# A change to a kernel

A Trainium2 kernel in raw Bass. Each change is traced through the code before it is run; then its result is given, and at the end why.

## The inputs

From the reference program:

~~~python
D_MODEL = 1024
BATCH = 1
SEQ = 512
DEPTH = 2
N_META = 16
HG_HEADS = 8
HG_KDIM = 128
HG_VDIM = 128
HG_WIDTH = HG_HEADS * HG_VDIM
HG_QK_WIDTH = HG_HEADS * HG_KDIM
CHUNK = 16
AT_HEADS = 8
AT_HEAD_DIM = 64
AT_WIDTH = AT_HEADS * 2 * AT_HEAD_DIM
MIX_WIDTH = HG_WIDTH + AT_WIDTH
Q_BLOCK = 128
ROPE_THETA = 10000.0
NORM_EPS = 1e-6
F_FLOOR = 1e-30
IN_COLS = (HG_QK_WIDTH, HG_QK_WIDTH, HG_QK_WIDTH, HG_WIDTH, HG_WIDTH,
           AT_WIDTH, AT_WIDTH, AT_WIDTH, AT_WIDTH)
IN_WIDTH = 9216
kernel_name = "hymba_hgrn2_diffattn_encoder"
_drawn_inputs = setup_inputs
def setup_inputs(seed: int = 0) -> dict:
    key = jax.random.key(seed)
    ks = jax.random.split(key, 10)
    f32 = jnp.float32
    return {
        "x": jax.random.normal(ks[0], (BATCH, SEQ, D_MODEL), f32),
        "meta_tokens": jax.random.normal(ks[1], (N_META, D_MODEL), f32),
        "norm_g": 1.0 + 0.02 * jax.random.normal(ks[2], (DEPTH, D_MODEL), f32),
        "w_in": jax.random.normal(ks[3], (DEPTH, D_MODEL, IN_WIDTH), f32) * D_MODEL ** -0.5,
        "hg_lb_logits": jax.random.normal(ks[4], (DEPTH, 2, HG_QK_WIDTH), f32),
        "hg_norm_g": 1.0 + 0.02 * jax.random.normal(ks[5], (DEPTH, HG_VDIM), f32),
        "diff_lambda": 0.1 * jax.random.normal(ks[6], (DEPTH, 4, AT_HEAD_DIM), f32),
        "diff_subln_g": 1.0 + 0.02 * jax.random.normal(ks[7], (DEPTH, 2 * AT_HEAD_DIM), f32),
        "w_out": jax.random.normal(ks[8], (DEPTH, MIX_WIDTH, D_MODEL), f32) * MIX_WIDTH ** -0.5,
        "final_norm_g": 1.0 + 0.02 * jax.random.normal(ks[9], (D_MODEL,), f32),
    }
def setup_inputs(seed=0):
    import zlib
    import numpy as np
    out = dict(_drawn_inputs(seed))
    spreads = {}
    factors = {'hg_norm_g': 4.737, 'diff_subln_g': 6.23, 'final_norm_g': 2.855}
    for name, (base, spread) in spreads.items():
        noise = np.random.default_rng([zlib.crc32(name.encode()), seed]).standard_normal(out[name].shape)
        drawn = base * np.exp(spread * noise) if base else spread * noise
        out[name] = jnp.asarray(drawn.astype(out[name].dtype))
    for name, factor in factors.items():
        out[name] = (out[name] * factor).astype(out[name].dtype)
    return out
~~~

## The kernel

This version passes the check below. Parts that the changes do not touch are left out, as marked.

~~~python
import math
from contextlib import ExitStack
import concourse.bass as bass
import numpy as np
from concourse import mybir
P = 128
DEPTH = 2
D_MODEL = 1024
N_META = 16
SEQ = 512
T = N_META + SEQ
HALF = T // 2
HG_HEADS = 8
AT_HEADS = 8
AT_HEAD_DIM = 64
HEADS = HG_HEADS + AT_HEADS
KT = D_MODEL // P
IN_TILES = 9216 // P
OUT_TILES = D_MODEL // P
NORM_EPS = 1e-6
# ... lines 21 to 26 stand in the diff
AT_TILES = ("aq", "ak", "av", "ag")
LAST = DEPTH - 1
SCALED = ("zf", "zb", "q", "v", "g", "av", "ag")
REAL_ONLY = ("q", "g", "aq", "ag", "outA", "outB", "outC")
STAGE_USE = {"zf": 0, "zb": 1, "g": 2, "aq": 0, "ak": 1, "ag": 2}
TOTALS_AT = {}
# ... lines 33 to 36 left out
TOTALS = _at
EARLY_TILES = 4
EARLY_K = KT - 1
def layer_units():
    units = []
    for c in range(HEADS):
        units += [(what, c, i, c - 1) for i, what in enumerate(HG_TILES if c < HG_HEADS else AT_TILES)]
# ... lines 44 to 49 left out
UNITS = layer_units()
LAYER_UNITS = len(UNITS)
FIRST_UNIT = {c: next(i for i, u in enumerate(UNITS) if u[1] == c and u[0] != "outA") for c in range(HEADS)}
# ... lines 53 to 61 left out
HG_STEPS = LEVELS + 5
# ... lines 63 to 73 left out
STACK_AFTER = {FIRST_UNIT[c] + (12 if c == HG_HEADS + 1 else 6): c - HG_HEADS for c in range(HG_HEADS, HEADS)}
def steps_of(c):
    return HG_STEPS if c < HG_HEADS else AT_STEPS
def mix_step(c):
    return HG_STEPS - 2 if c < HG_HEADS else 2 if c == HG_HEADS else 3
# ... lines 79 to 114 left out
def units_after(c, s):
    earlier, now = pieces_by(c, s - 2), pieces_by(c, s - 1)
    last = {i: at for at, (i, k) in enumerate(fed_pieces(c)) if k == pieces_per_unit(c) - 1}
    return [i for i, at in last.items() if earlier <= at < now]
# ... lines 119 to 128 left out
def gated_by(l, what, c):
    at = l * (3 * HG_HEADS + AT_HEADS)
    if what == "ag":
        return at + 3 * HG_HEADS + c - HG_HEADS + 1
    return at + 3 * c + STAGE_USE[what] + 1
def units_left(c):
    return units_after(c, steps_of(c)) if c >= 0 else ()
def landed():
    steps = {}
    for c in range(HEADS):
        for s in range(steps_of(c) + 1):
            for i in units_after(c, s):
                steps[i] = HG_STEPS * c + s
    return steps
LANDED = landed()
def raised():
    steps, taken = {}, set()
    for i, at in sorted(LANDED.items()):
        while at in taken:
            at += 1
        steps[i] = at
        taken.add(at)
    return steps
RAISED = raised()
def late_by(c, s, steps):
    return [i for i in LANDED if LANDED[i] + steps.get(UNITS[i][0], steps["any"]) == HG_STEPS * c + s]
def units_taken(c, s):
    return late_by(c, s, {"av": 0 if c == HG_HEADS else 1, "any": 0})
def units_gated(c, s):
    return [i for i in late_by(c, s, {"any": 1}) if UNITS[i][0] in ("zf", "zb", "g", "ag")]
def units_raised(c, s):
    return [i for i in RAISED if RAISED[i] == HG_STEPS * c + s]
def units_cut(c, s):
    return [i for i in RAISED if RAISED[i] + 1 == HG_STEPS * c + s]
def units_followed(c, s):
    wide = c == HG_HEADS
    return late_by(c, s, {"ak": 2 if wide else 1, "ag": 2 if wide else 3, "outA": 0, "outB": 0, "any": 2})
def split_turn(c, i):
# ... lines 167 to 172 stand in the diff
    f32r = mybir.dt.float32r
    i32 = mybir.dt.int32
# ... lines 175 to 182 stand in the diff
            return ctx.enter_context(nc.sbuf_tensor(name, shape, dt))
        def sem(name):
            return ctx.enter_context(nc.semaphore(name))
# ... lines 186 to 190 left out
        w_raw = sb("w_raw", [P, N_RAW, KT, P])
        w_hi = sb("w_hi", [P, N_CUT, KT, P], f32r)
        w_lo = sb("w_lo", [P, N_CUT, KT, P], f32r)
        masks = sb("masks", [P, LEVELS - 1, P], i32)
        ident = sb("ident", [P, P])
        ones = sb("ones", [P, P])
        cos_sin = sb("cos_sin", [P, 2, T])
        g_in = sb("g_in", [P, DEPTH, KT])
        g_final = sb("g_final", [P, KT])
        g_hg = sb("g_hg", [P, DEPTH])
        g_at = sb("g_at", [P, DEPTH])
        lb = sb("lb", [P, DEPTH, 2 * HG_HEADS])
        one_minus_lb = sb("one_minus_lb", [P, DEPTH, 2 * HG_HEADS])
        lb_work = sb("lb_work", [P, 4, 2 * HG_HEADS])
        lam_sum = sb("lam_sum", [P, DEPTH, 2])
        lam = sb("lam", [P, DEPTH])
# ... lines 207 to 218 left out
        q_stack = sb("q_stack", [P, 2, T], f32r)
        k_stack = sb("k_stack", [P, 2, T], f32r)
        k_low = sb("k_low", [P, 2, T], f32r)
# ... lines 222 to 228 stand in the diff
        state_b = sb("state_b", [P, N_CHUNKS, P])
        lam_in = state_f[:, :, :].rearrange("p a (b d) -> p a b d", b=2)
        lam_prod = state_b[:, 0:DEPTH, :].rearrange("p a (b d) -> p (a b) d", b=2)
        score = sb("score", [P, N_CHUNKS, P])
# ... lines 233 to 248 left out
        pair = ctx.enter_context(nc.psum_tensor("pair", [P, 2, 512], f32))
        far = ctx.enter_context(nc.psum_tensor("far", [P, 2, 512], f32))
        main, meta = far[:, 0, :], far[:, 1, :]
# ... lines 252 to 254 left out
        x_in = [sem(f"x_in{k}") for k in range(KT)]
        gain_in = sem("gain_in")
        raw_in = [sem(f"raw_in{i}") for i in range(N_RAW)]
# ... lines 258 to 263 left out
        evacuated = [sem(f"evacuated{i}") for i in range(2)]
# ... lines 265 to 271 left out
        near_done = sem("near_done")
        near_read = sem("near_read")
        k_copied = sem("k_copied")
        q_copied = sem("q_copied")
# ... lines 276 to 281 stand in the diff
        k_ready = sem("k_ready")
        kv_done = sem("kv_done")
        states_ready = sem("states_ready")
        o_done = sem("o_done")
        sq_ready = sem("sq_ready")
        o_taken = sem("o_taken")
# ... lines 288 to 335 left out
        def wait_tile(eng, n, k):
            tile = tile_order(n)[k]
            if n == 0:
                eng.wait_ge(x_in[tile], 16)
            elif tile < EARLY_TILES - 1:
                eng.wait_ge(last_added, (n - 1) * (EARLY_TILES - 1) + tile + 1)
            else:
                t = (n - 1) * LAYER_UNITS + (OUT_C if tile == EARLY_TILES - 1 else unit_of(tile))
                eng.wait_ge(evacuated[t % 2], evac_count(t))
# ... lines 345 to 347 left out
        def chunk(c):
            return slice(N_META + c * P, N_META + (c + 1) * P)
        def evac_count(t):
            return t // 2 + 1
        def result(t):
            return pair if t % LAYER_UNITS == THIRD_UNIT else proj[t % 2]
        def last_out(l, j):
            own = proj[(l * LAYER_UNITS + OUT_C) % 2]
            if l == LAST:
                return (pair, own)[j % 2][:, j // 2:j // 2 + 1, :]
            return (pair, own, far, pair)[j][:, :, :]
# ... lines 359 to 377 left out
        def normed(n):
            return slice(N_META if n == DEPTH else 0, T)
# ... lines 380 to 385 left out
        last_unit = DEPTH * LAYER_UNITS - 1
        def turned_out(j, half):
            other = 1 - last_unit % 2
            return ((pair[:, 0, :], pair[:, 1, :]), (main[:, :], proj[other][:, 1, :]),
                    (proj[other][:, 0, :], proj[1 - other][:, 0, :]), (pair[:, 0, :], pair[:, 1, :]))[j][half]
# ... lines 391 to 394 left out
        def halves_of(c, first, m, cols_at, n):
            at = ops[:, c % 2, first, cols_at:cols_at + n]
            return bass.AP(tensor=at.tensor, offset=at.offset,
                           ap=[[8 * T, P], [2 * m, n // (2 * m)], [T + m, 2], [1, m]])
        def moved_halves(c, first, m):
            at = 0 if m < N_META else N_META
            whole = halves_of(c, first, m, at, T - at)
            part, blocks, half, one = whole.ap
            return bass.AP(tensor=whole.tensor, offset=whole.offset, ap=[part, half, blocks, one])
        def own_dots():
            at = dots[:, 0, :]
            return bass.AP(tensor=at.tensor, offset=at.offset, ap=[at.ap[0], [2, T // 2], [T + 1, 2]])
        def next_dots():
            at = dots[:, 0, :]
            return bass.AP(tensor=at.tensor, offset=at.offset + 1, ap=[at.ap[0], [2, T // 2], [T - 1, 2]])
        def products_done(g, lv):
            return g * PRODUCTS + lv - 1
        def facing_totals(m, first):
            at = gate_f[:, :, 0:T] if m == 1 else totals[:, :, TOTALS_AT[m]:TOTALS]
            skip = 1 if m == N_META else 0
            n_pairs = (T if m < N_META else SEQ) // (2 * m)
            across = at.ap[1][0]
# ... lines 417 to 422 stand in the diff
            def stack_other(a):
                sp.wait_ge(stack_lo, 4 * a + 2)
                for comp, rows in enumerate(comps):
                    sp.dma_start(q_stack[comps[1 - comp], comp, :].bitcast(f32), gate_f[rows, 2, :])\
                        .then_inc(stacked, 16)
                sp.wait_ge(stack_hi, 4 * (a + 1))
# ... lines 429 to 437 stand in the diff
                if u == N_RAW:
                    for dst, src in ((ident[:, :], identity), (lb[:, :, :], lb_logits), (g_hg[:, :], hg_gain),
                                     (g_at[:, :], at_gain), (g_final[:, :], final_g),
                                     (lam_in[:, :, :, :], lambdas)):
                        sp.dma_start(dst, src).then_inc(consts_in, 16)
                if u == N_RAW + 1:
                    sp.dma_start(masks[:, :, :], level_masks).then_inc(masks_in, 16)
                    sp.dma_start(cos_sin[:, :, :], rope).then_inc(tables_in, 16)
                if u == LAYER_UNITS:
                    sp.wait_ge(stage_read, 3 * HEADS)
                    sp.dma_start(cos_sin[:, :, :], rope).then_inc(tables_in, 16)
                if u >= N_RAW:
                    sp.wait_ge(lo_cut, u - N_RAW + 1)
# ... lines 451 to 456 stand in the diff
                sp.dma_start(out_t[j], rows_out(j)).then_inc(out_stored, 16)
            sp.wait_ge(out_stored, 16 * N_CHUNKS)
        @block.gpsimd
        def _(pool):
# ... lines 461 to 466 left out
            pool.memset(cols[:, 7, :], 0.0).then_inc(pads_set, 1)
# ... lines 468 to 485 left out
            for l in range(DEPTH):
# ... lines 487 to 493 left out
        def _(act):
            own = [0]
            first_squares = [0]
            def step(ins):
                own[0] += 1
                ins.then_inc(act_step, 1)
                return own[0]
            def cut_high(u):
                act.wait_ge(raw_in[u % N_RAW], 16 * (u // N_RAW + 1))
                if u >= N_CUT:
                    act.wait_ge(unit_done, u - N_CUT + 1)
                act.activation(w_hi[:, u % N_CUT, :, :], w_raw[:, u % N_RAW, :, :], ACT.Copy)\
# ... lines 506 to 512 left out
            def cut_u_high(l, k):
                tile = tile_order(l)[k]
                if k == 0 and l > 0:
                    act.wait_ge(unit_done, (l - 1) * LAYER_UNITS + OUT_B)
# ... lines 517 to 519 left out
                act.activation(u_hi[:, tile, :], h[:, tile, :], ACT.Copy, scale=g_in[:, l, tile:tile + 1])\
# ... lines 521 to 525 left out
            def gain_out(k):
                tile = tile_order(DEPTH)[k]
                if k == 0:
                    act.wait_ge(stage_read, 3 * HEADS * DEPTH)
                wait_tile(act, DEPTH, k)
                act.activation(gained_out(tile), h[:, tile, N_META:T], ACT.Copy, scale=g_final[:, tile:tile + 1])\
                    .then_inc(gained, 1)
            def square_half(b):
                act.wait_ge(half_added, b + 1)
                if b == 0:
                    act.wait_ge(h_sq_added, DEPTH * (KT - 2) + KT - 4)
                tile = tile_order(DEPTH)[KT - 1]
                act.activation(decay[:, (KT - 1) % 4, h_half(b)], h[:, tile, h_half(b)], ACT.Square)\
                    .then_inc(half_squared, 1)
            def root_rows(j):
# ... lines 541 to 543 left out
                act.activation(rows_rms[:, j:j + 1], meta[:, j:j + 1], ACT.Sqrt,
                               bias=rows_base[:, j:j + 1]).then_inc(root_ready, 1)
            def scale_rows(j):
                act.wait_ge(rows_inv, j // 2 + 1)
                act.wait_ge(out_turned, 2 * j + 1)
                act.activation(rows_out(j)[:, 0, :], turned_out(j, 0), ACT.Copy, scale=rows_rms[:, j:j + 1])\
# ... lines 550 to 552 left out
            def raise_next(t):
                if t + N_CUT < DEPTH * LAYER_UNITS:
                    cut_high(t + N_CUT)
            def evacuate(l, i):
                what, c, j, _ = UNITS[i]
                t = l * LAYER_UNITS + i
                if what in ("aq", "ak"):
# ... lines 560 to 563 left out
                    act.activation(rows_of(l, what, stage[:, use % 2, 0, :]), grown(l, what, proj[t % 2]), ACT.Copy,
                                   scale=AT_HEAD_DIM ** -0.5 if what == "aq" else 1.0)\
                        .then_inc(evacuated[t % 2], 1)
            def gate(l, i):
                what, c, _, _ = UNITS[i]
                t = l * LAYER_UNITS + i
                use = (l * HEADS + c) * 3 + STAGE_USE[what]
                a, b = (stage[:, use % 2, x, tokens(l, what)] for x in range(2))
                if what in ("zf", "zb"):
                    d = 0 if what == "zf" else 1
                    row = d * HG_HEADS + c
                    act.wait_ge(evacuated[t % 2], evac_count(t))
# ... lines 576 to 582 left out
                    act.activation(ops[:, c % 2, (KF, KB)[d], :], b, ACT.Copy,
                                   scale=one_minus_lb[:, l, row:row + 1]).then_inc(k_scaled, 1)
                elif what in ("g", "ag"):
                    act.wait_ge(evacuated[t % 2], evac_count(t))
                    if what == "g":
                        act.activation(a, b, ACT.Sigmoid).then_inc(gated, 1)
                    else:
# ... lines 590 to 596 stand in the diff
                chunks = query_chunks(n // HEADS)
                for j in range(chunks):
                    rows = P if j < N_CHUNKS else N_META
                    ins = act.activation(o_rows[0:rows, j, :], o_rows[0:rows, j, :], ACT.Copy,
# ... lines 601 to 605 left out
            def copy_first_level(g):
# ... lines 607 to 609 left out
                act.activation(score[:, :, :], pair[:, 0, :].rearrange("p (c n) -> p c n", c=N_CHUNKS),
                               ACT.Copy).then_inc(level_read, 1)
            def raise_dots(g):
                act.wait_ge(dots_ready, 2 * (g + 1))
                act.activation(dots_hi[:, :, :], dots, ACT.Copy).then_inc(dots_raised, 1)
            def copy_keys(g, c, lv):
# ... lines 616 to 621 left out
                act.activation(dst, halves_of(c, KF, m, first, T - first), ACT.Copy).then_inc(k_copied, 1)
            def copy_queries(g, c, lv):
# ... lines 624 to 629 left out
                act.activation(dst, halves_of(c, QB, m, first, T - first), ACT.Copy).then_inc(q_copied, 1)
            def hgrn(l, c, s):
# ... lines 632 to 641 left out
                if s == TURN_KEYS:
                    copy_v(n)
                    act.wait_ge(k_turned, 2 * g + 1)
                    act.activation(cols[:, 0:4, :], pair[:, 0, :].rearrange("p (c n) -> p c n", c=4),
                                   ACT.Copy).then_inc(k_ready, 1)
                if s == TURN_KEYS + 1:
                    act.wait_ge(k_turned, 2 * g + 2)
                    step(act.activation(cols[:, 4:7, :],
                                        pair[:, 1, 0:3 * P].rearrange("p (c n) -> p c n", c=3), ACT.Copy))
                    act.activation(cols[0:N_META, 7, :], meta[0:N_META, 0:P], ACT.Copy)\
                        .then_inc(k_ready, 1)
                if s == HG_STEPS - 1:
# ... lines 654 to 657 left out
                    ins = act.activation(o_rows[:, 0:N_CHUNKS, :],
                                         main[:, :].rearrange("p (c n) -> p c n", c=4), ACT.Copy)
                    if chunks > N_CHUNKS:
                        step(ins)
                        ins = act.activation(o_rows[0:N_META, N_CHUNKS, :], meta[0:N_META, 0:P], ACT.Copy)
                    ins.then_inc(o_taken, 1)
                    act.wait_ge(o_taken, n + 1)
                    for j in range(chunks):
                        rows = P if j < N_CHUNKS else N_META
                        ins = act.activation(cols[0:rows, j, :], o_rows[0:rows, j, :], ACT.Square,
# ... lines 668 to 672 left out
            def copy_turned(a, j, chunks_before):
                rows = P if j < 4 else N_META
                act.wait_ge(p_turned, chunks_before + j + 1)
                step(act.activation(cols[:, 0:4, 0:rows],
                                    main[:, :].rearrange("p (c n) -> p c n", c=4)[:, :, 0:rows],
                                    ACT.Copy))
                act.activation(cols[0:N_META, 4, 0:rows], meta[0:N_META, 0:rows], ACT.Copy)\
                    .then_inc(pt_ready, 1)
            def attend(l, c, s):
# ... lines 682 to 696 left out
                if comp == 0 and 2 <= i < 2 + chunks:
# ... lines 698 to 704 left out
                    act.activation(o_rows[0:rows, j, :], meta[0:rows, 0:P], ACT.Copy, scale=inv)\
                        .then_inc(pv_read if j < chunks - 1 else o_taken, 1)
                    if j < chunks - 1:
                        act.wait_ge(pv_read, before(a, 4, AT_HEADS) + j + 1)
                    else:
                        act.wait_ge(o_taken, n + 1)
# ... lines 711 to 725 left out
            def round_mixed(l, c):
                n = l * HEADS + c
                if c >= HG_HEADS:
                    act.wait_ge(unit_done, l * LAYER_UNITS + OUT_A_END)
                act.wait_ge(mixed, n + 1)
                ts = tokens(l, "outA")
                act.activation(mix_hi[:, c % 8, ts], mixed_t[:, ts], ACT.Copy).then_inc(mix_hi_ready, 1)
# ... lines 733 to 805 left out
        def _(dve):
            own = [0]
            def step(ins):
                own[0] += 1
                ins.then_inc(dve_step, 1)
                return own[0]
# ... lines 812 to 843 left out
            def prepare_gains():
                dve.wait_ge(lb_exp, 2)
                for l in range(DEPTH):
# ... lines 847 to 856 left out
            def cut_low(u):
                dve.wait_ge(hi_cut, u + 1)
                dve.tensor_tensor(w_lo[:, u % N_CUT, :, :], w_raw[:, u % N_RAW, :, :],
                                  w_hi[:, u % N_CUT, :, :].bitcast(f32), ALU.subtract).then_inc(lo_cut, 1)
            def cut_after(l, units):
                for i in units:
                    if l * LAYER_UNITS + i + N_CUT < DEPTH * LAYER_UNITS:
                        cut_low(l * LAYER_UNITS + i + N_CUT)
# ... lines 865 to 874 left out
            def cut_u_low(l, k):
# ... lines 876 to 878 left out
                dve.scalar_tensor_tensor(u_lo[:, tile, :], h[:, tile, :], g_in[:, l, tile:tile + 1],
# ... lines 880 to 887 left out
            def evacuate(l, i):
# ... lines 889 to 891 left out
                t = l * LAYER_UNITS + i
# ... lines 893 to 908 left out
                else:
                    if l * HEADS + c > 0:
                        dve.wait_ge(v_turned, l * HEADS + c)
# ... lines 912 to 917 stand in the diff
                else:
                    dve.wait_ge(unit_done, last_unit + 1)
                tile = tile_order(DEPTH)[KT - 1]
                dve.tensor_tensor(h[:, tile, h_half(b)], h[:, tile, h_half(b)],
                                  proj[last_unit % 2][:, b, 0:SEQ // 2], ALU.add).then_inc(half_added, 1)
            def gain_half(b):
                tile = tile_order(DEPTH)[KT - 1]
# ... lines 925 to 927 left out
            def base_rows():
                dve.wait_ge(squares_summed, 1)
                dve.tensor_scalar(rows_base[:, :], main[:, 0:N_CHUNKS], D_MODEL * NORM_EPS, None, ALU.add)\
                    .then_inc(base_ready, 1)
            def invert_rows(b):
                dve.wait_ge(root_ready, DEPTH + 2 * (b + 1))
# ... lines 934 to 939 left out
            def follow(l, i):
                what, c, j, _ = UNITS[i]
                t = l * LAYER_UNITS + i
                n = l * HEADS + c
                if what in ("outA", "outB"):
                    dve.wait_ge(unit_done, t + 1)
                    sums = rows_of(l, what, h[:, j, :])
                    dve.tensor_tensor(sums, sums, grown(l, what, proj[t % 2]), ALU.add)\
                        .then_inc(evacuated[t % 2], 1)
# ... lines 949 to 951 left out
                if what == "outC":
                    for tile in range(EARLY_TILES):
                        first = l * LAYER_UNITS + unit_of(tile)
                        dve.wait_ge(evacuated[first % 2], evac_count(first))
# ... lines 956 to 960 left out
                        dve.tensor_tensor(sums, sums, grown(l, what, last_out(l, tile)), ALU.add)\
                            .then_inc(last_added if tile < EARLY_TILES - 1 else evacuated[t % 2], 1)
# ... lines 963 to 965 left out
                if what in ("aq", "ak"):
                    dve.wait_ge(evacuated[t % 2], evac_count(t))
# ... lines 968 to 1006 left out
            def copy_level(g, lv):
# ... lines 1008 to 1015 left out
                dve.copy_predicated(score[:, :, :], mask, src).then_inc(level_read, 1)
# ... lines 1017 to 1043 left out
            def start_operands(l, c):
# ... lines 1045 to 1052 left out
                dve.wait_ge(evacuated[t % 2], evac_count(t))
# ... lines 1054 to 1088 left out
            def chain_back(g):
# ... lines 1090 to 1093 left out
                at = TOTALS_AT[P]
# ... lines 1095 to 1099 left out
            def chain_forward(g):
                dve.wait_ge(kv_done, 2 * g + 2)
                w = step(dve.tensor_copy(state_f[:, 0, :], pair[:, 1, 0:P]))
                at = TOTALS_AT[P]
# ... lines 1104 to 1177 left out
            def row_max(a, i, comp):
                rows = P if i < 4 else N_META
                dve.wait_ge(s_done, 2 * before(a, 5, AT_HEADS) + 2 * i + comp + 1)
                dve.tensor_reduce(neg_max[0:rows, i % 2, comp:comp + 1], pair[0:rows, :, both],
# ... lines 1182 to 1209 left out
            dve.wait_ge(gain_in, 16)
            after(step(dve.tensor_scalar(g_in[:, :, :], g_in[:, :, :], math.sqrt(D_MODEL), None, ALU.mult)))
# ... lines 1212 to 1219 left out
            for u in range(2, N_CUT):
                cut_low(u)
            for l in range(DEPTH):
                invert_roots(l)
                for i in range(len(HG_TILES)):
# ... lines 1225 to 1228 left out
                        evacuate(l, 1)
                        prepare_lower_bounds()
                    if 1 <= i <= 2:
# ... lines 1232 to 1237 stand in the diff
                        for i in ahead:
                            follow(l, i)
                        if c == HG_HEADS:
                            cut_after(l, units_cut(c, s))
                        (hgrn if c < HG_HEADS else attend)(l, c, s)
                        if c == 0 and s == 1:
                            follow(l, len(HG_TILES) - 1)
# ... lines 1245 to 1247 left out
                            finish_turn(l, i)
                        for i in range(2):
                            if s == low_steps(l, c)[i] and HG_HEADS <= c + 1 < HEADS:
# ... lines 1251 to 1256 stand in the diff
                        if c != HG_HEADS:
                            cut_after(l, units_cut(c, s))
                scale_output(l * HEADS + HEADS - 1)
# ... lines 1260 to 1269 left out
                for i in range(OUT_C, LAYER_UNITS - (l == LAST)):
# ... lines 1271 to 1277 left out
            add_squares(DEPTH, KT - 2)
# ... lines 1279 to 1290 left out
        def _(pe):
            def piece(l, i, k):
                what, c, j, _ = UNITS[i]
                t = l * LAYER_UNITS + i
                if k == 0:
                    pe.wait_ge(lo_cut, t + 1)
                    if i == THIRD_UNIT:
                        if l > 0:
                            before_it = (l - 1) * LAYER_UNITS + OUT_C
                            pe.wait_ge(evacuated[before_it % 2], evac_count(before_it))
                    elif t >= 2:
                        pe.wait_ge(evacuated[t % 2], evac_count(t - 2))
# ... lines 1303 to 1312 left out
                wh, wl = w_hi[:, t % N_CUT, tile, :], w_lo[:, t % N_CUT, tile, :]
# ... lines 1314 to 1320 left out
            def last_piece(l, tile):
                t = l * LAYER_UNITS + OUT_C
                if tile == 0:
                    pe.wait_ge(lo_cut, t + 1)
                elif tile == 1:
                    pe.wait_ge(evacuated[t % 2], evac_count(t - 2))
                elif tile == EARLY_TILES - 1 and l < LAST:
                    pe.wait_ge(last_added, l * (EARLY_TILES - 1) + 1)
                wh, wl = w_hi[:, t % N_CUT, tile, :], w_lo[:, t % N_CUT, tile, :]
# ... lines 1330 to 1347 left out
            def warm_up():
                pe.wait_ge(ones_set, 1)
                for _ in range(WARM_UP):
                    pe.matmul(main[:, 0:P], ones[:, :], ones[:, :], start=True, stop=True)
            def half_piece(b, k):
                t = last_unit
                if b == k == 0:
                    pe.wait_ge(lo_cut, t + 1)
                    pe.wait_ge(evacuated[t % 2], evac_count(t - 2))
                wh, wl = w_hi[:, t % N_CUT, k, :], w_lo[:, t % N_CUT, k, :]
# ... lines 1358 to 1362 left out
            def sum_squared():
                pe.wait_ge(h_sq_added, (DEPTH + 1) * (KT - 2))
                for j in range(N_CHUNKS):
                    ins = pe.matmul(main[:, j:j + 1], sq[:, chunk(j)], ones[:, 0:1], start=True, stop=True)
                ins.then_inc(squares_summed, 1)
            def sum_last(b):
                pe.wait_ge(half_squared, b + 1)
                if b == 1:
                    pe.wait_ge(root_ready, DEPTH + 2)
                for j in range(2 * b, 2 * b + 2):
                    ins = pe.matmul(meta[:, j:j + 1], decay[:, (KT - 1) % 4, chunk(j)], ones[:, 0:1],
                                    start=True, stop=True)
                ins.then_inc(last_summed, 1)
            def turn_rows(j, halves_now=(0, 1)):
                for half in halves_now:
# ... lines 1378 to 1383 left out
                    if j == 2 and half == 0:
                        pe.wait_ge(evacuated[(last_unit - 1) % 2], evac_count(last_unit - 1))
                    if j == 3:
                        pe.wait_ge(out_by_dve if half else out_by_act, 1)
                    for tile in range(4 * half, 4 * half + 4):
                        at = (tile - 4 * half) * P
                        ins = pe.transpose(turned_out(j, half)[:, at:at + P],
                                           gained_out(tile)[:, j * P:(j + 1) * P], ident[:, :])
                    ins.then_inc(out_turned, 1)
            def turn_v(l, c):
                if l == 0 and c == 0:
                    pe.wait_ge(consts_in, 16 * 6)
                t = l * LAYER_UNITS + FIRST_UNIT[c] + (3 if c < HG_HEADS else 2)
# ... lines 1397 to 1404 stand in the diff
                    pe.wait_ge(parity_set, 1)
                if n > 0:
                    pe.wait_ge(o_taken, n)
                if n > 0 and n % HEADS == 0:
                    pe.wait_ge(mixed, n)
                pe.wait_ge(dots_cut, g + 1)
                for part, x in enumerate((dots_hi, dots_lo)):
                    for row in range(2):
                        first, last = part + row == 0, part + row == 2
                        if l < LAST:
                            pe.matmul(meta[0:N_META, N_META:2 * N_META], parity[:, row, 0:N_META],
                                      x[:, row, 0:N_META], start=first, stop=last)
                        ins = pe.matmul(main[:, :], parity[:, row, :], x[:, row, N_META:T],
                                        start=first, stop=last)
                ins.then_inc(near_done, 1)
            def level(l, g, c, lv):
# ... lines 1421 to 1424 left out
                if lv < META_LEVELS and l < LAST:
                    pe.matmul(meta[0:N_META, lv * N_META:(lv + 1) * N_META], k_level[:, lv % 2, 0:N_META],
                              q_level[:, lv % 2, 0:N_META], start=True, stop=True)
                for j in range(N_CHUNKS):
                    ins = pe.matmul(pair[:, lv % 2, j * P:(j + 1) * P], k_level[:, lv % 2, chunk(j)],
                                    q_level[:, lv % 2, chunk(j)], start=True, stop=True)
                ins.then_inc(level_done, 1)
            def turn_main(n):
                pe.wait_ge(o_scaled, n + 1)
                for j in range(N_CHUNKS):
                    ins = pe.transpose(main[:, j * P:(j + 1) * P], o_rows[:, j, :], ident[:, :])
                ins.then_inc(o_turned, 1)
            def turn_meta(n):
                if n // HEADS == LAST:
                    return
                pe.transpose(meta[:, 0:P], o_rows[:, N_CHUNKS, :], ident[:, :])\
                    .then_inc(o_turned, 1)
            def hgrn(l, c, s):
                n, g = l * HEADS + c, l * HG_HEADS + c
                if 3 <= s <= LEVELS:
                    if s == 3:
                        if n > 0:
                            pe.wait_ge(o_taken, n)
# ... lines 1448 to 1457 left out
                elif s == TURN_KEYS:
                    pe.wait_ge(k_widened, (g + 1) * TURNS)
                    pe.wait_ge(level_read, products_done(g, LEVELS - 2))
                    for j in range(N_CHUNKS):
                        ins = pe.transpose(pair[:, 0, j * P:(j + 1) * P], ops[:, c % 2, KB, chunk(j)],
                                           ident[:, :])
# ... lines 1464 to 1467 left out
                elif s == TURN_KEYS + 1:
                    pe.wait_ge(level_read, products_done(g, LEVELS - 1))
                    for j in range(N_CHUNKS - 1):
                        pe.transpose(pair[:, 1, j * P:(j + 1) * P], ops[:, c % 2, KF, chunk(j)], ident[:, :])
# ... lines 1472 to 1479 stand in the diff
                    pe.wait_ge(k_ready, 2 * g + 2)
# ... lines 1481 to 1487 stand in the diff
                elif s == HG_STEPS - 1:
                    pe.wait_ge(states_ready, g + 1)
                    if c > 0:
# ... lines 1491 to 1497 stand in the diff
                            pe.matmul(out, ops[:, c % 2, QB, chunk(j)], state_b[:, j + 1, :],
                                      start=False, stop=True)
                        else:
                            ins = done
                    if l < LAST:
                        out = meta[:, 0:P]
# ... lines 1504 to 1506 left out
            def attend(l, c, s):
# ... lines 1508 to 1515 left out
                if i < chunks:
                    rows = P if i < 4 else N_META
                    cs = chunk(i) if i < 4 else slice(0, N_META)
                    if s > 0:
                        pe.wait_ge(exp_done, 2 * chunks_before + s)
                    for b, keys in enumerate(halves):
                        pe.matmul(pair[0:rows, b, both], q_stack[:, comp, cs], k_stack[:, comp, keys],
                                  start=True, stop=False)
                        ins = pe.matmul(pair[0:rows, b, both], q_stack[:, comp, cs], k_low[:, comp, keys],
# ... lines 1525 to 1529 left out
                    pe.wait_ge(v_ready, n + 1)
                    turn_main(n - 1)
                    turn_meta(n - 1)
# ... lines 1533 to 1540 stand in the diff
                if comp == 1 and 1 <= i < 1 + chunks:
                    j = i - 1
                    rows = P if j < 4 else N_META
                    if j == 0:
# ... lines 1545 to 1549 left out
                    for kk in range(4):
                        pe.transpose(main[:, kk * P:kk * P + rows], p[:, chunk(kk)], ident[0:rows, 0:rows])
                    pe.transpose(meta[0:N_META, 0:rows], p[:, 0:N_META], ident[0:rows, 0:rows])\
                        .then_inc(p_turned, 1)
            for l in range(DEPTH):
                if l == 0:
                    warm_up()
                for i in range(len(HG_TILES)):
# ... lines 1558 to 1561 left out
                for c in range(HEADS):
                    for s in range(steps_of(c)):
# ... lines 1564 to 1567 left out
                pe.wait_ge(o_taken, (l + 1) * HEADS)
# ... lines 1569 to 1578 left out
                for i in range(OUT_C + 1, LAYER_UNITS - (l == LAST)):
# ... lines 1580 to 1596 left out
def packed_weights(w_in, w_out):
    units = np.empty((DEPTH * LAYER_UNITS, P, KT, P), w_in.dtype)
    turn = np.arange(P).reshape(2, 2, 32).transpose(0, 2, 1).reshape(P)
    group = {"q": 0, "zf": 1, "zb": 2, "v": 3, "g": 4, "aq": 5, "ak": 6, "av": 7, "ag": 8}
    for l in range(DEPTH):
        for i, (what, c, j, _) in enumerate(UNITS):
# ... lines 1603 to 1607 left out
            else:
                at = group[what] * D_MODEL + (c % HG_HEADS) * P
                tile = w_in[l][:, at:at + P]
                if what in ("aq", "ak"):
                    tile = tile[:, turn]
            units[l * LAYER_UNITS + i] = tile.reshape(KT, P, P).transpose(1, 0, 2)
    return units
def constants():
# ... lines 1616 to 1624 left out
    pair = (row % AT_HEAD_DIM) // 2
    rope[:, 0] = np.cos(ang)[pair]
    rope[:, 1] = np.sin(ang)[pair] * np.where(row % 2 == 0, -1.0, 1.0)[:, None]
    return masks, np.eye(P, dtype=np.float32), rope
def kernel(x, meta_tokens, norm_g, w_in, hg_lb_logits, hg_norm_g, diff_lambda, diff_subln_g,
# ... lines 1630 to 1632 left out
    x, meta_tokens, norm_g, w_in, w_out = (np.asarray(a) for a in (x, meta_tokens, norm_g, w_in, w_out))
# ... lines 1634 to 1659 left out
~~~

## The check

Each version is built for the chip and then run in the instruction-level simulator with its race detector on. The run must end, and the outputs must be finite and agree with the reference within bounds. A version can fail by a data race, a semaphore race, a deadlock, NaN or inf, wrong values, a read of memory that it has not written, or a refusal by the build. The simulator fills memory that was never written with NaN and refuses most reads of bytes that still belong to an earlier tile.

## Change 1, to the kernel above

~~~diff
--- before.py
+++ after.py
@@ -21,6 +21,10 @@
 F_FLOOR = 1e-30
 ROPE_THETA = 10000.0
 N_CHUNKS = SEQ // P
+N_RAW = 2
+N_CUT = 3
+BLOCK = 32
+N_BLOCKS = P // BLOCK
 LEVELS = 8
 META_LEVELS = 5
 HG_TILES = ("zf", "zb", "q", "v", "g")
@@ -167,6 +171,18 @@
     return c == HG_HEADS or c > HG_HEADS + 1 and UNITS[i][0] == "ak"
 def turns_finished(c, s):
     return [i for i in units_followed(c, s - 1) if UNITS[i][0] in ("aq", "ak") and split_turn(c + 1, i)]
+def value_unit(c):
+    return FIRST_UNIT[c] + (3 if c < HG_HEADS else 2)
+def values_taken(c):
+    return LANDED[value_unit(c)] + (1 if c > HG_HEADS else 0)
+LAYER_STEPS = HEADS * HG_STEPS + 2
+def load_step(u):
+    l, i = divmod(u - N_RAW - N_CUT, LAYER_UNITS)
+    if i < len(HG_TILES):
+        return l * LAYER_STEPS - 1
+    if i in RAISED:
+        return l * LAYER_STEPS + min(RAISED[i] + 1, HEADS * HG_STEPS)
+    return l * LAYER_STEPS + HEADS * HG_STEPS
 def encoder_trunk(nc, x_t, w_units, norm_g, lb_logits, hg_gain, lambdas, at_gain, final_g,
                   level_masks, identity, rope, out_t):
     f32 = mybir.dt.float32
@@ -175,8 +191,6 @@
     ALU = mybir.AluOpType
     ACT = mybir.ActivationFunctionType
     X = mybir.AxisListType.X
-    N_RAW = 2
-    N_CUT = 3
     ctx = ExitStack()
     with ctx:
         def sb(name, shape, dt=f32):
@@ -222,7 +236,9 @@
         gates = sb("gates", [P, 2, T])
         dots_hi, dots_lo = q_stack, k_stack
         v_t = sb("v_t", [P, T])
-        v_main = sb("v_main", [P, N_CHUNKS, P])
+        v_blocks = sb("v_blocks", [P, N_CHUNKS * P])
+        v_rows = sb("v_rows", [P, N_BLOCKS, N_CHUNKS, BLOCK])
+        v_scratch = nc.dram_tensor("v_scratch", (P, N_BLOCKS, N_CHUNKS * BLOCK), f32, kind="Internal").ap()
         v_meta = sb("v_meta", [P, P])
         cols = sb("cols", [P, 2 * N_CHUNKS, P])
         state_f = sb("state_f", [P, N_CHUNKS, P])
@@ -276,6 +292,9 @@
         level_done = sem("level_done")
         level_read = sem("level_read")
         meta_read = sem("meta_read")
+        v_blocked = sem("v_blocked")
+        v_written = sem("v_written")
+        v_landed = sem("v_landed")
         v_turned = sem("v_turned")
         v_ready = sem("v_ready")
         k_turned = sem("k_turned")
@@ -417,6 +436,8 @@
             start, stride = (skip + 1, across - 1) if first == KF else (across + skip + 1, -across - 1)
             return bass.AP(tensor=at.tensor, offset=at.offset + start,
                            ap=[at.ap[0], [stride, 2], [2, n_pairs], [0, m]])
+        def v_main(j):
+            return v_rows[:, :, j, :]
         block = ctx.enter_context(nc.Block())
         @block.sync
         def _(sp):
@@ -429,9 +450,7 @@
                 for comp, rows in enumerate(comps):
                     sp.dma_start(k_stack[comps[1 - comp], comp, :].bitcast(f32),
                                  k_stack[rows, comp, :].bitcast(f32)).then_inc(stacked, 16)
-            sp.dma_start(g_in[:, :, :], norm_g).then_inc(gain_in, 16)
-            sp.dma_start(h[:, 0, :], x_t[:, 0, :]).then_inc(x_in[0], 16)
-            for u in range(DEPTH * LAYER_UNITS):
+            def load(u):
                 if u == 1:
                     for k in range(1, KT):
                         sp.dma_start(h[:, k, :], x_t[:, k, :]).then_inc(x_in[k], 16)
@@ -451,6 +470,40 @@
                 sp.dma_start(w_raw[:, u % N_RAW, :, :], w_units[u]).then_inc(raw_in[u % N_RAW], 16)
                 if u % LAYER_UNITS in STACK_AFTER:
                     stack_other(u // LAYER_UNITS * AT_HEADS + STACK_AFTER[u % LAYER_UNITS])
+            def loads_until(u, at):
+                while u < DEPTH * LAYER_UNITS and load_step(u) <= at:
+                    load(u)
+                    u += 1
+                return u
+            def write_values(n):
+                sp.wait_ge(v_blocked, n + 1)
+                if n > 0:
+                    sp.wait_ge(v_landed, 16 * n)
+                for i in range(N_BLOCKS):
+                    sp.dma_start(v_scratch[:, i, :].rearrange("(j c) x -> c j x", j=N_BLOCKS),
+                                 v_blocks[i * BLOCK:(i + 1) * BLOCK, :].rearrange("c (j x) -> c j x", j=N_BLOCKS))\
+                        .then_inc(v_written, 16)
+            def read_values(n):
+                sp.wait_ge(v_written, 16 * N_BLOCKS * (n + 1))
+                if n > 0:
+                    sp.wait_ge(o_taken, n)
+                sp.dma_start(v_rows[:, :, :, :].rearrange("p i h r -> p (i h r)"),
+                             v_scratch.rearrange("p i x -> p (i x)")).then_inc(v_landed, 16)
+            sp.dma_start(g_in[:, :, :], norm_g).then_inc(gain_in, 16)
+            sp.dma_start(h[:, 0, :], x_t[:, 0, :]).then_inc(x_in[0], 16)
+            u = 0
+            for l in range(DEPTH):
+                u = loads_until(u, l * LAYER_STEPS - 1)
+                write_values(l * HEADS)
+                for c in range(HEADS):
+                    for s in range(steps_of(c)):
+                        at = HG_STEPS * c + s
+                        if s == 1:
+                            read_values(l * HEADS + c)
+                        if c + 1 < HEADS and at == values_taken(c + 1) + 1:
+                            write_values(l * HEADS + c + 1)
+                        u = loads_until(u, l * LAYER_STEPS + at)
+                u = loads_until(u, l * LAYER_STEPS + HEADS * HG_STEPS)
             for j in range(N_CHUNKS):
                 sp.wait_ge(out_by_act, j + 1)
                 sp.wait_ge(out_by_dve, j + 1)
@@ -590,7 +643,6 @@
                         act.activation(a, b, ACT.Tanh, scale=0.5).then_inc(gated, 1)
             def copy_v(n):
                 act.wait_ge(v_turned, n + 1)
-                step(act.activation(v_main[:, :, :], main[:, :].rearrange("p (c n) -> p c n", c=4), ACT.Copy))
                 act.activation(v_meta[0:N_META, :], meta[0:N_META, 0:P], ACT.Copy).then_inc(v_ready, 1)
             def scale_output(n):
                 act.wait_ge(o_inv_ready, n + 1)
@@ -912,6 +964,14 @@
                     dst = v_t[:, :]
                 dve.tensor_tensor(rows_of(l, what, dst), grown(l, what, result(t)), rows_of(l, what, rms_inv),
                                   ALU.mult).then_inc(evacuated[t % 2], 1)
+            def block_values(l, c):
+                t, n = l * LAYER_UNITS + value_unit(c), l * HEADS + c
+                dve.wait_ge(evacuated[t % 2], evac_count(t))
+                if n > 0:
+                    dve.wait_ge(v_written, 16 * N_BLOCKS * n)
+                dve.transpose(v_blocks[:, :].rearrange("p (j h r) -> p h j r", j=N_BLOCKS, r=BLOCK),
+                              v_t[:, N_META:T].rearrange("p (h j c) -> p h j c", h=N_CHUNKS, c=BLOCK))\
+                    .then_inc(v_blocked, 1)
             def add_half(b):
                 if b == 0:
                     dve.wait_ge(half_done, 1)
@@ -1232,6 +1292,7 @@
                         follow(l, i - 1)
                     if i == 2:
                         start_operands(l, 0)
+                block_values(l, 0)
                 for c in range(HEADS):
                     for s in range(steps_of(c)):
                         ahead = [i for i in units_followed(c, s) if UNITS[i][0] in ("outA", "outB")]
@@ -1251,6 +1312,8 @@
                                 stack_low(l * AT_HEADS + c + 1 - HG_HEADS, i)
                         for i in units_taken(c, s):
                             evacuate(l, i)
+                        if c + 1 < HEADS and HG_STEPS * c + s == values_taken(c + 1):
+                            block_values(l, c + 1)
                         for i in units_followed(c, s):
                             if i not in ahead:
                                 follow(l, i)
@@ -1397,8 +1460,6 @@
                 pe.wait_ge(evacuated[t % 2], evac_count(t))
                 if l * HEADS + c > 0:
                     pe.wait_ge(o_taken, l * HEADS + c)
-                for j in range(N_CHUNKS):
-                    pe.transpose(main[:, j * P:(j + 1) * P], v_t[:, chunk(j)], ident[:, :])
                 pe.transpose(meta[0:N_META, 0:P], v_t[:, 0:N_META], ident[:, :]).then_inc(v_turned, 1)
             def near_level(l, g, n):
                 if g == 0:
@@ -1472,8 +1533,9 @@
                     pe.transpose(meta[0:N_META, 0:P], ops[:, c % 2, KF, 0:N_META], ident[:, :])\
                         .then_inc(k_turned, 1)
                     pe.wait_ge(k_ready, 2 * g + 1)
+                    pe.wait_ge(v_landed, 16 * (n + 1))
                     for j in range(N_CHUNKS):
-                        ins = pe.matmul(pair[:, 0, j * P:(j + 1) * P], cols[:, j, :], v_main[:, j, :],
+                        ins = pe.matmul(pair[:, 0, j * P:(j + 1) * P], cols[:, j, :], v_main(j),
                                         start=True, stop=True)
                     ins.then_inc(kv_done, 1)
                 elif s == TURN_KEYS + 2:
@@ -1481,7 +1543,7 @@
                     pe.matmul(pair[:, 1, 0:P], cols[:, 7, :], v_meta[:, :], start=True, stop=True)
                     for j in range(N_CHUNKS - 1):
                         ins = pe.matmul(pair[:, 1, (j + 1) * P:(j + 2) * P], cols[:, 4 + j, :],
-                                        v_main[:, j, :], start=True, stop=True)
+                                        v_main(j), start=True, stop=True)
                     ins.then_inc(kv_done, 1)
                     if c > 0:
                         turn_meta(n - 1)
@@ -1491,7 +1553,7 @@
                         pe.wait_ge(mixed, n)
                     for j in range(N_CHUNKS):
                         out = main[:, j * P:(j + 1) * P]
-                        pe.matmul(out, score[:, j, :], v_main[:, j, :], start=True, stop=False)
+                        pe.matmul(out, score[:, j, :], v_main(j), start=True, stop=False)
                         done = pe.matmul(out, ops[:, c % 2, QF, chunk(j)], state_f[:, j, :], start=False,
                                          stop=(j == 3))
                         if j < 3:
@@ -1533,8 +1595,10 @@
                 if comp == 0 and 2 <= i < 2 + chunks:
                     j = i - 2
                     pe.wait_ge(pt_ready, chunks_before + j + 1)
+                    if j == 0:
+                        pe.wait_ge(v_landed, 16 * (n + 1))
                     for kk in range(4):
-                        pe.matmul(meta[:, 0:P], cols[:, kk, :], v_main[:, kk, :],
+                        pe.matmul(meta[:, 0:P], cols[:, kk, :], v_main(kk),
                                   start=(kk == 0), stop=False)
                     pe.matmul(meta[:, 0:P], cols[:, 4, :], v_meta[:, :],
                               start=False, stop=True).then_inc(pv_done, 1)
~~~

### Trace

1. Hunks in order.
 - N_RAW, N_CUT, BLOCK=32 and N_BLOCKS=4 become module names.
 - `value_unit`, `values_taken`, `LAYER_STEPS` and `load_step` are new step tables.
 - `v_main` [P,4,P] goes. `v_blocks` [P,512], `v_rows` [P,4,4,32] and DRAM `v_scratch` [128,4,128] come in.
 - Semaphores `v_blocked`, `v_written` and `v_landed` are new.
 - `v_main(j)` is now the view `v_rows[:, :, j, :]`.
 - SP: the load loop becomes `load(u)` and `loads_until`, interleaved with `write_values` and `read_values`.
 - ACT: `copy_v` loses its copy out of `main`.
 - DVE: `block_values` is new, called once per layer for head 0 and in the step loop for head c+1.
 - PE: `turn_v` loses four transposes into `main`. The kv, output and attention matmuls read `v_main(j)`, with waits on `v_landed`.

2. Data movement. The VectorE transpose works on 32×32 blocks only, as the Trainium skill's VectorE page states. The input is viewed as p h j c and the output as p h j r, so `v_blocks[32i+c, j, h, r] = v_t[32i+r, 16+128h+32j+c]`. Write i puts `v_blocks[32i+c, (j x)]` at `v_scratch[32j+c, i, x]` with x=(h r), shape [32,4,128] on both sides. The read gives `v_rows[p, i, h, r] = v_t[32i+r, 16+128h+p]` for p=32j+c. Then `v_main(j)` flattened over (i, r) is v dimension 32i+r for chunk j, which equals the old transposed chunk. The layout is right.

3. Operand legality. `v_main(j)` is one partition dimension, a step of 128 elements ×4 and a step of 1 ×32, so 128 elements per partition, matching a 128-column output. The SBUF DMA sides keep partitions in dim 0 alone. The transpose takes f32 SBUF to SBUF with three free dimensions. Whether the builder wants matching ranks is not printed; nothing shown refuses it.

4. Could a DMA count be met early? For n=0, four writes raise `v_written` to 64, and `read_values(0)` waits 64, the full total. `write_values(1)` waits `v_landed` ≥ 16, and that read itself needed all 64. So only one group is ever in flight on `v_written`, and one DMA on `v_landed`. At n=1 the read waits 128. The DMA page's warning about two DMAs sharing one semaphore is met, since every wait is for the complete sum.

5. Are buffers reused safely? `v_blocks` is rewritten by `block_values(n)` after `v_written` ≥ 64n, when the last writes have landed. `v_scratch` is rewritten after `v_landed` ≥ 16n. `v_rows` is rewritten by read n after `o_taken` ≥ n, past the previous head's last matmul. The first consumer of the new `v_rows` waits `v_landed` ≥ 16(n+1), at TURN_KEYS+1 or at j==0 of attention. `v_t` is read by the transpose and later rewritten by DVE's own evacuation, which first waits `v_turned` ≥ n.

6. Removed blocks. The copy out of `main` went with its four transposes. `v_ready` still follows the `v_meta` copy, and `main` has no value reader left. Nothing waits on bytes that no longer come.

7. SP order against loads. `load(u)` needs `lo_cut` ≥ u−1, that is `cut_low(u-2)`, which DVE issues at `RAISED[u-5] + 1`. For units in `RAISED`, `load_step` gives that step, capped at `HEADS * HG_STEPS`. ACT's `cut_high(i+3)` at RAISED[i] needs load i+3, placed at RAISED[i−2]+1, which is no later than RAISED[i]−1 when RAISED grows with the unit. `read_values` for head c at s==1 waits for the previous head's `o_taken`, whose loads were issued at smaller steps. No cycle is seen through the loads. The piece schedule (`pieces_by`, `fed_pieces`) is left out.

8. DVE order: does each `block_values` come after the evacuation that it waits for? It begins with `dve.wait_ge(evacuated[t % 2], evac_count(t))`, where t is the value unit. That increment comes from DVE's own `evacuate`, which writes `v_t` with `.then_inc(evacuated[t % 2], 1)`; ACT's `evacuate` handles only "aq" and "ak". So the call must stand behind `evacuate(l, i)` in DVE program order.

9. HGRN targets 1 to 7: `value_unit` is "v". `units_taken` gives it offset "any": 0, so it is evacuated at step LANDED. `values_taken(c+1)` adds 0, and the new call stands after `for i in units_taken(c, s)` in the same step. The order holds. Head 0 is evacuated in the prologue before `block_values(l, 0)`.

10. Targets 10 to 15: the running head is 9 to 14, so "av" has offset 1 and is evacuated at LANDED+1. `values_taken` adds 1: same step, after it. Target 9: the running head is 8, offset 0, evacuated at LANDED, blocked at LANDED+1. This is safe and one step late.

11. Target 8: the running head is 7. `units_taken(7, s)` uses `"av": 0 if c == HG_HEADS else 1`; 7 is not 8, so the evacuation falls at LANDED+1. `values_taken(8)` uses `1 if c > HG_HEADS else 0`; 8 > 8 is false, so the call falls at LANDED. The condition in `units_taken` is on the running head, the one in `values_taken` on the target head, and they disagree here. With LANDED = 13·7+s, DVE at step s meets `block_values(0, 8)` first; the evacuation of that unit comes at s+1 on the same queue.

12. Could the wait be satisfied some other way? `evac_count(t) = t // 2 + 1` counts evacuations of units with t's parity, and unit t itself must make the last. A later unit t+2 cannot supply it, because PE's piece waits `evacuated[t % 2]` ≥ `evac_count(t - 2)` before reusing the bank. So DVE waits for its own later instruction.

13. One escape: if unit "av" of head 8 landed exactly at step 104 (c=8, s=0), the offset would be 0 and the order would hold. "av" is third of aq, ak, av, ag, with "ag" still to be fed in the same head, so a landing at the very last boundary is unlikely. The piece counts that would settle it are left out.

14. What follows: VectorE is FIFO, so nothing behind the wait runs. SP then stops at `write_values(8)` on `v_blocked`, and PE and ACT run out of evacuations and cuts.

15. Weighing. Layout, DMA counts and buffer reuse hold. The order at the hand-over from head 7 to head 8 in layer 0 does not: DVE blocks on an increment that it issues one step later, on every schedule. The forecast is a hang, with the unprinted feed schedule and builder shape rules as the remaining doubt.

Verdict before the run: it deadlocks (chance of passing: 15 in 100).

### Result

The version deadlocked.

~~~text
DeadlockException: Deadlock detected!
simulate(): machine quiescent with 7 timeline(s) still parked — deadlock:
  Core 0: DVE waits for ACT, ACT waits for DVE.
  Core 0: DVE is stuck at I-5502 (EventSemaphore, just before kernel.py:972): evacuated0 (Sem120) is 21 and must be >= 22. ACT I-1864 (Activation, kernel.py:617) would add 1, but comes 17 instructions after I-1840, where ACT is stuck; 67 more instructions would add to it.
  Core 0: ACT is stuck at I-1840 (Activation, kernel.py:784): mixed (Sem153) is 6 and must be >= 7. DVE I-5513 (TensorScalarPtr, kernel.py:1201) would add 1, but comes 6 instructions after I-5502, where DVE is stuck; 25 more instructions would add to it.
  Core 0: PE is stuck at I-11629 (EventSemaphore, just before kernel.py:1556): states_ready (Sem144) is 7 and must be >= 8. DVE I-5511 (TensorScalarPtr, kernel.py:1166) would add 1, but comes 5 instructions after I-5502, where DVE is stuck; 8 more instructions would add to it.
  Core 0: PL is stuck at I-879 (TensorTensor, kernel.py:536): mix_hi_ready (Sem154) is 6 and must be >= 7. ACT I-1840 (Activation, kernel.py:784) would add 1, but ACT is stuck at it; 25 more instructions would add to it.
  Core 0: SP is stuck at I-238 (EventSemaphore, just before kernel.py:483): v_blocked (Sem136) is 8 and must be >= 9. DVE I-5503 (StreamTranspose, kernel.py:972) would add 1, but comes 1 instruction after I-5502, where DVE is stuck; 23 more instructions would add to it.
~~~

## Trying a fix

Step 11 found this fault. DVE stops at I-5502 with `evacuated0` at 21 of 22: `evac_count(42)` is 22, likely "av" of head 8. `values_taken(8)` adds 0 where `units_taken(7, s)` adds 1, so the call needs one step more. SP's `v_blocked` 8 of 9 is that head.

~~~diff
--- before.py
+++ after.py
@@ -175,5 +175,5 @@
     return FIRST_UNIT[c] + (3 if c < HG_HEADS else 2)
 def values_taken(c):
-    return LANDED[value_unit(c)] + (1 if c > HG_HEADS else 0)
+    return LANDED[value_unit(c)] + (1 if c >= HG_HEADS else 0)
 LAYER_STEPS = HEADS * HG_STEPS + 2
 def load_step(u):
~~~

For target 8 the transpose now falls at LANDED+1, behind `evacuate` in the same step, and SP's write moves to LANDED+2. Targets 9 to 15 were already at or behind theirs. The risk is that LANDED+2 leaves head 7's last step, 12, so that the write is never issued; the pending `mixed` increment suggests a stall no later than step 10, which just fits. A later stall or a fault in the untested attention part may still show. Chance of passing: 77 in 100.

The patched version passed the check.

The run confirms that the call for target 8 now stands behind its evacuation, which cures the fault; no chip ran it. All of the change stays. Target 9 is still blocked one step after its evacuation, more order than it needs but harmless. The forecast's "no later than step 10" was a guess that rested on left-out lines; the pass shows only that LANDED+2 stayed within head 7.

## Why change 1 failed

An engine that issues in order cannot get past a wait whose count needs an increment that its own later instruction makes. That VectorE's queue is strict FIFO comes from the Trainium skill's TensorE page. Before the change the value unit's evacuation was awaited here by PE, in `turn_v`, on another queue than DVE's, so DVE could run on to its own `evacuate`. The message names ACT I-1864 as an instruction that would add to `evacuated0`. ACT's `evacuate` handles only "aq" and "ak", so that increment belongs to a later unit, which PE's wait for `evac_count(t - 2)` holds behind the missing one; freeing ACT alone would not release DVE. A chip would hang too (not run).

The trace in hindsight. The forecast was right. Step 11 decided it, by comparing the running-head test with the target-head test, and step 12 closed the other way out.

Step 14 is false in "PE and ACT run out of evacuations and cuts": PE is stuck on `states_ready` (7 of 8) and ACT on `mixed` (6 of 7).

Step 13 was a guess on left-out piece counts; the result settles it, since head 7's `states_ready` is still due and so the unit landed within head 7. Its escape was also false: the call for target 8 is tested only with c = 7, at steps 91 to 103, so a landing at step 104 would have left `block_values(0, 8)` and `write_values(8)` uncalled, and `read_values(8)` would have waited on `v_written` without end. Step 3's open doubt about rank is settled as well: the program was built, with StreamTranspose I-5503 in it. Step 7 rested on the left-out piece schedule; the patched version shows no load cycle in the simulator.

To carry over. When a change adds a consumer on the same in-order queue as its producer and places it by a separately written step table, evaluate both tables at the boundary between the two kinds of head, noting whether each condition tests the running head or the target head.
